# A change to a kernel

A Trainium2 kernel in raw Bass. Each change is traced through the code before it is run; then its result is given, and at the end why.

## The inputs

From the reference program:

~~~python
D_MODEL = 2048
BATCH = 1
SEQ = 512
DEPTH = 1
DEC_BATCH = 8
DEC_SEQ = 1
PAST_LEN = 4096
PAGE_SIZE = 128
GROUP_WIDTH = D_MODEL // 4
SSD_WIDTH = GROUP_WIDTH
SSD_HEAD_DIM = 64
SSD_HEADS = SSD_WIDTH // SSD_HEAD_DIM
SSD_GROUPS = 2
SSD_STATE = 64
SSD_CONV = 4
SSD_CHUNK = 128
XBC_WIDTH = SSD_WIDTH + 2 * SSD_GROUPS * SSD_STATE
S5_WIDTH = GROUP_WIDTH
S5_CH = 16
S5_GROUPS = S5_WIDTH // S5_CH
S5_STATE = 64
SC_WIDTH = GROUP_WIDTH
SC_CONV = 3
POOL_WIDTH = GROUP_WIDTH
POOL_WINDOWS = (2, 4, 8, 16)
POOL_GROUP = POOL_WIDTH // len(POOL_WINDOWS)
POOL_HIST = max(POOL_WINDOWS) - 1
N_MEM = 256
XA_HEADS = 4
XA_HEAD_DIM = D_MODEL // XA_HEADS
D_FF = 4 * D_MODEL
EPS = 1e-6
IN_SPLIT_SIZES = (SSD_WIDTH, XBC_WIDTH, SSD_HEADS, S5_WIDTH, SC_WIDTH, SC_WIDTH, SC_WIDTH, POOL_WIDTH)
IN_WIDTH = sum(IN_SPLIT_SIZES)
kernel_name = 'hymba_ssd_s5_conv_pool_step'
~~~

The reference program's inputs, by name, type and shape:

~~~text
x_prompt: float32 [1, 512, 2048]
x_sample: float32 [8, 1, 2048]
mem_prompt: float32 [1, 256, 2048]
state_ssd_conv: float32 [1, 8, 3, 768]
state_ssd: float32 [1, 8, 8, 64, 64]
state_s5_re: float32 [1, 8, 32, 64]
state_s5_im: float32 [1, 8, 32, 64]
state_sconv: float32 [1, 8, 2, 512]
state_pool: float32 [1, 8, 15, 512]
cache_mem_k: float32 [1, 8, 256, 4, 512]
cache_mem_v: float32 [1, 8, 256, 4, 512]
norm_mix_g: float32 [1, 2048]
w_in: float32 [1, 2048, 3848]
ssd_conv_w: float32 [1, 4, 768]
ssd_conv_b: float32 [1, 768]
ssd_dt_bias: float32 [1, 8]
ssd_a_log: float32 [1, 8]
ssd_d: float32 [1, 8]
s5_lam_re: float32 [1, 32, 64]
s5_lam_im: float32 [1, 32, 64]
s5_log_dt: float32 [1, 32]
s5_b_re: float32 [1, 32, 64, 16]
s5_b_im: float32 [1, 32, 64, 16]
s5_c_re: float32 [1, 32, 16, 64]
s5_c_im: float32 [1, 32, 16, 64]
s5_d: float32 [1, 512]
s5_w_glu: float32 [1, 512, 512]
s5_b_glu: float32 [1, 512]
sc_conv_w: float32 [1, 3, 512]
pool_w: float32 [1, 4, 128, 128]
pool_scale: float32 [1, 512]
mix_out_g: float32 [1, 2048]
w_out: float32 [1, 2048, 2048]
norm_xa_g: float32 [1, 2048]
norm_mem_g: float32 [1, 2048]
w_q: float32 [1, 2048, 2048]
w_k: float32 [1, 2048, 2048]
w_v: float32 [1, 2048, 2048]
w_o: float32 [1, 2048, 2048]
norm_mlp_g: float32 [1, 2048]
w_up: float32 [1, 2048, 8192]
w_down: float32 [1, 8192, 2048]
final_norm_g: float32 [2048]
~~~

## The kernel

This version passes the check below. Parts that the changes do not touch are left out, as marked.

~~~python
from contextlib import ExitStack
import numpy as np
import concourse.bass as bass
from concourse import mybir
from concourse.alu_op_type import AluOpType as ALU
F32 = mybir.dt.float32
F32R = mybir.dt.float32r
ACT = mybir.ActivationFunctionType
AX = mybir.AxisListType
P = 128
D = 2048
KT = D // P
SEQ = 512
# ... lines 14 to 19 stand in the diff
DFF = 4 * D
EPS = 1e-6
NH = 8
HD = 64
CH = 128
NC = SEQ // CH
NST = 16
# ... lines 27 to 43 left out
NCH = SEQ // LC
# ... lines 45 to 49 left out
FIRST = (0, 2, 1, 3)
# ... lines 51 to 75 left out
    def __call__(self, ins, sem=None):
        sem = sem or self.own
        ins.then_inc(sem, 1)
        self.n[sem] = self.n.get(sem, 0) + 1
        at = self.n[sem]
# ... lines 81 to 91 left out
def build(nc, io, consts_ap, outs):
# ... lines 93 to 95 left out
    xscr = nc.dram_tensor("xscr", [P, KT, TOK], F32, kind="Internal").ap()
# ... lines 97 to 102 left out
    R_H = base
    R_A = R_H + KT * TOK * 4
    R_B = R_A + 2 * KT * TOK * 4
    R_W = R_B + 2 * KT * TOK * 4
    R_S = R_W + 10 * 4096
    here = {"at": R_S}
    def at(name, shape, off, dt=F32):
        return nc.alloc_sbuf_tensor_at(name, shape, dt, offset=off)
    def small(name, shape, dt=F32):
        n = 4
        for s in shape[1:]:
            n *= s
        t = at(name, shape, here["at"], dt)
        here["at"] += (n + 31) // 32 * 32
        assert here["at"] <= 229344, here["at"]
        return t
    ctx = ExitStack()
    with ctx:
        def sem(name):
            return ctx.enter_context(nc.semaphore(name))
        h = at("h", [P, KT, TOK], R_H)
        xT = at("xT", [P, KT, TOK], R_H)
        y = at("y", [P, KT, TOK], R_H)
        LO = KT * TOK * 4
        xh = at("xh", [P, KT, TOK], R_A, F32R)
        xl = at("xl", [P, KT, TOK], R_A + LO, F32R)
# ... lines 129 to 139 left out
        raw = at("raw", [P, 2, 1024], R_W)
        whi = at("whi", [P, 4, 1024], R_W + 8192, F32R)
        wlo = at("wlo", [P, 4, 1024], R_W + 8192 + 16384, F32R)
        xnat = at("xnat", [P, 5, D], R_B)
        mnat = at("mnat", [P, 2, D], R_B + 32768)
        msq = at("msq", [P, D], R_B + 24576)
# ... lines 146 to 151 stand in the diff
        plnat = at("plnat", [NS * PH, GW], R_H + 16640 + 5120)
        memh = at("memh", [P, KT, NMEM], R_B, F32R)
        meml = at("meml", [P, KT, NMEM], R_B + 16384, F32R)
        dte = at("dte", [NH, 3, TOK], R_H + 16640)
# ... lines 156 to 175 left out
        turn = at("turn", [P, 2, NST, NCH], R_H + 23808)
# ... lines 177 to 224 left out
        idn = small("idn", [P, P])
        ones = small("ones", [P, P])
        causal = small("causal", [P, P])
        mks = small("mks", [P, 112])
        gains = small("gains", [P, 6, KT])
# ... lines 230 to 233 left out
        dtb = small("dtb", [NH, 4])
        rB = small("rB", [P, TOK])
        po = at("po", [P, XAD], here["at"])
        ssq = small("ssq", [P, TOK])
# ... lines 238 to 247 stand in the diff
        plS = small("plS", [P, 4, NS])
        h0 = small("h0", [P, 2, NST, NS])
        sde = small("sde", [NH, 8])
        scn = small("scn", [P, 4, 10])
        cvt = small("cvt", [P, 6, 11])
        plt = small("plt", [P, 4, 23])
        s5o = small("s5o", [P, 2, NS + 1, NST])
        rmem = small("rmem", [P, 8])
# ... lines 256 to 261 stand in the diff
        prs = small("prs", [NS, NMEM])
        selq = small("selq", [48, NS], F32R)
        ssc = small("ssc", [P, 2, NS])
        rT = small("rT", [P, 8])
# ... lines 266 to 269 left out
        aux = ctx.enter_context(nc.psum_tensor("aux", [P, 4, 512], F32))
        s = Signals()
        s.cst_in = sem("cst_in")
        s.gain_in = sem("gain_in")
# ... lines 274 to 284 left out
        s.xs_st = sem("xs_st")
        s.raw0 = sem("raw0")
        s.raw1 = sem("raw1")
        s.w_hi = sem("w_hi")
        s.w_lo = sem("w_lo")
        s.pe_unit = sem("pe_unit")
        s.tile_free = sem("tile_free")
        s.x_tr = sem("x_tr")
        s.x_ev = sem("x_ev")
        s.split_hi = sem("split_hi")
        s.split_lo = sem("split_lo")
        s.sq_done = sem("sq_done")
        s.ss_done = sem("ss_done")
# ... lines 298 to 305 stand in the diff
        s.st_ev = sem("st_ev")
# ... lines 307 to 313 stand in the diff
        s.s5_ask = sem("s5_ask")
        s.s5_mm = sem("s5_mm")
# ... lines 316 to 345 left out
        s.cst2_in = sem("cst2_in")
# ... lines 347 to 426 left out
        s.pool_own = sem("pool_own")
        raw_rdy = (s.raw0, s.raw1)
        x_in = (s.x_in0, s.x_in1, s.x_in2, s.x_in3)
# ... lines 430 to 436 left out
        def halves(t):
            return t.rearrange("p (a b) -> p a b", a=2)
# ... lines 439 to 463 left out
        ctx.enter_context(nc.allow_non_contiguous_dma(reason="small parameters and states"))
        block = ctx.enter_context(nc.Block())
# ... lines 466 to 479 stand in the diff
                                            C_U5 + P * (slot // 2):C_U5 + P * (slot // 2) + P]).then_inc(raw_rdy[pos % 2], 16)
            def load(T, slot, src, shape):
                sp.wait_ge(s.w_hi, 4 * T + (slot - 1))
                sp.wait_ge(s.w_lo, 4 * T + (slot - 1))
                dst = raw[:, slot % 2, :].rearrange("p (k n) -> p k n", n=shape)
                sp.dma_start(dst, src).then_inc(raw_rdy[slot % 2], 16)
# ... lines 486 to 490 left out
            def dma(out, in_, sm):
                sp.dma_start(out, in_).then_inc(sm, 16)
# ... lines 493 to 502 stand in the diff
            dma(dwt[:], kp(io["w_in"])[:, :, C_DT:C_DT + NH], s.cst2_in)
            dma(dtb[:, 0:1], io["ssd_dt_bias"].rearrange("(h a) -> h a", a=1), s.cst2_in)
            dma(dtb[:, 1:2], io["ssd_a_log"].rearrange("(h a) -> h a", a=1), s.cst2_in)
            with sp.Fori(1, 10) as p:
# ... lines 507 to 509 left out
            sp.wait_ge(s.s5_y, 4)
            for i in range(2):
                sp.dma_start(mnat[:, i, :], io["mem"][P * i:P * i + P, :]).then_inc(s.mem_in, 16)
# ... lines 513 to 521 left out
            def load_piece(hd, i):
                n = 16 * hd + i
                kv, b = i // NS, i % NS
                if n >= 4:
                    j = n - 4
                    if (j % 16) < NS:
                        sp.wait_ge(s.ss_ev, NS * (j // 16) + j % 16 + 1)
                    else:
                        sp.wait_ge(s.spv, 2 * (j // 16) + (j % 16 - NS) // 4 + 1)
                else:
                    sp.wait_ge(s.split_lo, 32 + 16)
                src = io["cache_k" if kv == 0 else "cache_v"][b].rearrange("(m p) n -> p m n", p=P)
                sp.dma_start(piece[:, n % 4, :, :], src[:, :, XAD * hd:XAD * hd + XAD]).then_inc(pc_in[n % 4], 16)
# ... lines 535 to 573 left out
            for c in range(4):
                sp.wait_ge(s.f_nat, taken(5 * c + 5, True))
                sp.wait_ge(s.f_dve, taken(5 * c + 5, False))
# ... lines 577 to 579 left out
            sp.wait_ge(s.out_st, 16 * N_OUT)
        @block.gpsimd
        def _(pool):
            step = Steps(pool, s.pool_own)
            def lo_unit(T, slot):
                pool.wait_ge(s.w_hi, 4 * T + slot + 1)
                pool.tensor_tensor(wlo[:, slot, :], raw[:, slot % 2, :], whi[:, slot, :].bitcast(F32),
                                   ALU.subtract).then_inc(s.w_lo, 1)
            def lo_first(pos):
                pool.wait_ge(s.w_hi, pos + 1)
                pool.tensor_tensor(wlo[:, FIRST[pos], :], raw[:, pos % 2, :], whi[:, FIRST[pos], :].bitcast(F32),
                                   ALU.subtract).then_inc(s.w_lo, 1)
# ... lines 592 to 605 stand in the diff
                    pool.wait_ge(s.s5_dv, 1)
                else:
# ... lines 608 to 623 left out
            for k in range(12):
                pool.wait_ge(s.oh_hi, k + 1)
                pool.tensor_tensor(ol[:, k, :], q[:, k, :], oh[:, k, :].bitcast(F32), ALU.subtract).then_inc(s.oh_lo, 1)
# ... lines 627 to 629 left out
        def _(act):
            step = Steps(act, s.act_own)
            def hi_units(first, last, T0=T_KV):
                for g in range(first, last):
# ... lines 634 to 636 left out
                    act.activation(whi[:, slot, :], raw[:, slot % 2, :], ACT.Copy).then_inc(s.w_hi, 1)
            def hi_first(pos):
                act.wait_ge(raw_rdy[pos % 2], 16 * (pos // 2 + 1))
                act.activation(whi[:, FIRST[pos], :], raw[:, pos % 2, :], ACT.Copy).then_inc(s.w_hi, 1)
            def hi_turn(T):
                hi_slots(T, range(4))
            def hi_slots(T, slots):
                for slot in slots:
                    act.wait_ge(raw_rdy[slot % 2], 32 * T + 16 * (slot // 2 + 1))
                    act.wait_ge(s.pe_unit, 4 * T + (slot - 3))
                    act.activation(whi[:, slot, :], raw[:, slot % 2, :], ACT.Copy).then_inc(s.w_hi, 1)
# ... lines 648 to 657 stand in the diff
                rows(20 + 16 * i, 16, io[g].rearrange("(i h) n -> i (h n)", h=2))
            rows(52, 24, io["ssd_conv_w"].rearrange("j (k p) -> (j k) p", p=P))
            rows(76, 6, io["ssd_conv_b"].rearrange("(k p) -> k p", p=P))
# ... lines 661 to 672 stand in the diff
                act.wait_ge(s.row_tr, 2)
                t = lin[:, 2, 0:106]
                for out, src in ((s5p[:, 5, :], t[:, 0:16]), (c4[:, 0, :], t[:, 16:20]),
                                 (s5p[:, 3:5, :].rearrange("p a b -> p (a b)"), t[:, 20:52]),
                                 (cvw[:].rearrange("p k j -> p j k"), t[:, 52:76].rearrange("p (j k) -> p j k", j=4)),
                                 (cvb[:], t[:, 76:82]),
# ... lines 679 to 701 stand in the diff
            def turned(t):
                return t.rearrange("p (j k) -> p k j", j=LC)
            def lanes(t):
                return t.rearrange("(g c) n -> c g n", c=16)
            def turn_u(f):
# ... lines 707 to 709 left out
                step(act.activation(turned(up[:, f % 2, 0:SEQ]), chunked(u5[:, f, 0:SEQ]), ACT.Copy))
                step(act.activation(up[:, f % 2, SEQ:TOK], u5[:, f, SEQ:TOK], ACT.Copy))
# ... lines 712 to 727 stand in the diff
            dma(scnat[:], io["state_sconv"], s.st_in)
            dma(plnat[:], io["state_pool"], s.st_in)
            act.wait_ge(s.s5_ask, 1)
            act.activation(s5p[:, 5, :], s5p[:, 5, :], ACT.Exp).then_inc(s.s5_act, 1)
            act.wait_ge(s.s5_ask, 2)
# ... lines 733 to 748 stand in the diff
            def s5_weights(f):
                act.wait_ge(s.s5_mm, mm_n(f, 1))
                for c in range(2):
                    act.activation(etw[:, c, :, :].rearrange("p a b -> p (a b)"), aux[:, c, :], ACT.Copy).then_inc(s.s5_ac, 1)
                act.wait_ge(s.s5_mm, mm_n(f, 2))
                act.wait_ge(s.fp_st, 16 * (f + 1))
                act.activation(fw[:], aux[:, 2, 0:P], ACT.Copy).then_inc(s.s5_ac, 1)
# ... lines 756 to 761 left out
            def s5_rows_out(f):
                if f >= 1:
                    act.wait_ge(s.ys_st, 144 * f)
                for i in range(2):
                    act.wait_ge(s.s5_mm, mm_n(f, 4 + i))
                    act.activation(yc[:, i:8:2, :], aux[:, 2 + i, 0:4 * NY].rearrange("p (a b) -> p a b", a=4),
                                   ACT.Copy).then_inc(s.s5_ac, 1)
# ... lines 769 to 782 left out
            def mem_rows(g):
                for k in range(4 * g, 4 * g + 4):
                    act.wait_ge(s.mem_tr, k + 1)
                    act.activation(memh[:, k, :], aux[:, k % 4, 0:NMEM], ACT.Copy,
                                   scale=gains[:, 3, k:k + 1]).then_inc(s.mem_hi, 1)
            def store_tile(t):
                act.wait_ge(s.tile_free, t + 1)
# ... lines 790 to 805 stand in the diff
                    if n == 51:
# ... lines 807 to 809 left out
                        act.activation(rmem[:, 2:4], rmem[:, 2:4], ACT.Sqrt).then_inc(s.mem_r, 1)
# ... lines 811 to 859 left out
            act.activation(cvt[:], xb[:, :, SEQ:SEQ + 11], ACT.Copy).then_inc(s.tails, 1)
# ... lines 861 to 910 left out
            def pool_tail(i):
                act.activation(plt[:, i, :], pu[:, i % 2, SEQ:PH + TOK], ACT.Copy).then_inc(s.tails, 1)
# ... lines 913 to 929 left out
            def norm_squares(j, ready, count):
                act.wait_ge(ready, count)
                for i in range(4):
                    act.wait_ge(s.ss_done, KT + 4 * j + max(i - 1, 0))
                    act.activation((sqt, hsq)[i % 2][:], y[:, 4 * NORM_ORDER[j] + i, :], ACT.Square).then_inc(s.sq_done, 1)
# ... lines 935 to 978 left out
            def mix_hi(k):
                act.activation(mixh[:, k, :], y[:, k, :], ACT.Copy).then_inc(s.split_hi, 1)
# ... lines 981 to 996 left out
            act.wait_ge(s.split_lo, KT + 8)
            dma(h[:, 8:16, :], xscr[:, 8:16, :], s.h_in)
            act.wait_ge(s.split_lo, KT + 12)
# ... lines 1000 to 1002 left out
            act.wait_ge(s.split_lo, 2 * KT)
# ... lines 1004 to 1016 left out
            def residual_pair(m, n, t, mo, g):
                for i in range(2):
                    act.wait_ge(s.tile_free, t + (i + 1))
                    act.wait_ge(s.ss_done, n + i)
                    src = flat(h)[:, bass.ds(TOK * (m + i), TOK)]
                    act.activation(flat(mo)[:, bass.ds(TOK * (m + i), TOK)], src, ACT.Copy,
                                   scale=gains[:, g, bass.ds(m + i, 1)]).then_inc(s.split_hi, 1)
                    act.activation(sqt[:], src, ACT.Square).then_inc(s.sq_done, 1)
# ... lines 1025 to 1036 left out
            def o_hi(first, last):
                for k in range(first, last):
                    act.activation(oh[:, k, :], q[:, k, :], ACT.Copy).then_inc(s.oh_hi, 1)
            for hd in range(XAH):
# ... lines 1041 to 1045 left out
                for tt in range(4):
# ... lines 1047 to 1050 left out
                    act.activation(pr[:], aux[:, 2, 0:NMEM], ACT.Exp, scale=SCALE,
                                   bias=smx[:, 1:2], accum_out=smx[:, 2:3]).then_inc(s.p_exp, 1)
# ... lines 1053 to 1063 left out
                act.activation(prs[:], aux[0:NS, 2, 0:NMEM], ACT.Exp, scale=SCALE, bias=smx[0:NS, 5:6],
                               accum_out=smx[0:NS, 6:7]).then_inc(s.sp_exp, 1)
# ... lines 1066 to 1070 left out
            for k in range(12, KT):
                act.wait_ge(s.o_ev, k + 1)
                act.activation(oh[:, k, 0:SEQ], q[:, k, 0:SEQ], ACT.Copy).then_inc(s.oh_hi, 1)
            act.wait_ge(s.so_ev, XAH)
            act.activation(oh[:, 12:KT, SEQ:TOK], q[:, 12:KT, SEQ:TOK], ACT.Copy).then_inc(s.oh_hi, 1)
# ... lines 1076 to 1079 left out
            def up_pair(c, p):
                hi_turn(16 * c + p + (T_MLP + 1))
                for i in range(2):
                    act.wait_ge(s.tile_free, 32 * c + 2 * p + (O_MLP + i + 1))
                    step(act.activation(hsq[:], upr[:], ACT.Square), s.up_sq)
                    act.activation(fh[:, bass.ds(2 * p + i, 1), :], hsq[:], ACT.Copy).then_inc(s.hid_hi, 1)
# ... lines 1086 to 1099 left out
            def last_pair(p):
                for i in range(2):
                    act.wait_ge(s.tile_free, 2 * p + (O_MLP + 32 * (N_CHUNK - 1) + 16 + i + 1))
                    act.wait_ge(s.ss_done, 2 * p + (4 * KT + i))
                    act.activation(sqt[:], flat(h)[:, bass.ds(TOK * (2 * p + i), TOK)], ACT.Square).then_inc(s.sq_done, 1)
# ... lines 1105 to 1108 left out
            act.wait_ge(s.inv_done, 8)
            act.activation(rT[:, 0:5], rT[:, 0:5], ACT.Sqrt).then_inc(s.r_ready, 1)
            act.wait_ge(s.r_ready, 8)
            for m, (c, t) in enumerate(turned_units):
                if by_act(m):
                    n = P if t < 4 else NS
                    act.wait_ge(s.f_tr, m + 1)
                    act.activation(ynat[0:n, t, 512 * c:512 * c + 512], turned_bank(m)[0:n, :], ACT.Copy,
                                   scale=rT[0:n, t:t + 1]).then_inc(s.f_nat, 1)
        @block.tensor
        def _(pe):
            step = Steps(pe, s.pe_own)
            def out_unit(T, i, half, t, hi, lo, ready, order):
# ... lines 1122 to 1124 left out
                pe.wait_ge(s.w_lo, 4 * T + slot + 1)
# ... lines 1126 to 1142 left out
            def token_sums(n, count):
                pe.wait_ge(s.ss_done, count)
# ... lines 1145 to 1147 left out
                mm.then_inc(s.stat_mm, 1)
            def token_spread(n):
                pe.wait_ge(s.r_ready, n + 1)
# ... lines 1151 to 1154 left out
                mm.then_inc(s.stat_mm, 1)
            def statistics(n, count, bank):
                pe.wait_ge(s.ss_done, count)
                for f in range(2):
                    mm = pe.matmul(aux[:, bank + f, 0:HALF], ones[:], ssq[:, HALF * f:HALF * f + HALF],
                                   start=True, stop=True)
                mm.then_inc(s.stat_mm, 1)
            pe.wait_ge(s.cst_in, 16)
            pe.wait_ge(s.gain_in, 16 * 8)
            pe.transpose(lin[:, 0, 0:96], grow[:], idn[0:96, 0:96]).then_inc(s.row_tr, 1)
# ... lines 1165 to 1181 stand in the diff
                    pe.wait_ge(s.w_lo, 2)
                if kk == 8:
                    pe.wait_ge(s.w_lo, 4)
                if kk >= 0:
                    pe.wait_ge(s.split_lo, kk + 1)
                    for i in range(2):
# ... lines 1188 to 1190 left out
                        for part, (w, m) in enumerate(((wh, xh), (wh, xl), (wl, xh))):
                            for f in range(2):
                                mm = pe.matmul(lin[:, 2 * i + f, 0:HALF], w, m[:, kk, HALF * f:HALF * f + HALF],
                                               start=(kk == 0 and part == 0), stop=(kk == KT - 1 and part == 2))
                        if kk == 7 and i == 0:
# ... lines 1196 to 1209 stand in the diff
                pe.wait_ge(s.pool_own, 1 + 6 * (f + 1))
                pe.wait_ge(s.s5_dv, dv_n(f, 1))
# ... lines 1212 to 1249 left out
            def kv_units(first, last):
                for g in range(first, last):
# ... lines 1252 to 1255 left out
                    pe.wait_ge(s.w_lo, 4 * T_KV + g + 1)
                    for j in range(2):
                        kk = 2 * u + j
# ... lines 1259 to 1264 left out
            def keys(hd):
                pe.wait_ge(s.kh_in, 16 * hd + 16)
                if hd == 0:
                    pe.wait_ge(s.inv_done, 6)
# ... lines 1269 to 1275 left out
            def o_part(i, half, first, last):
                slot = i + 2 * half
                if first % 8 == 0:
                    pe.wait_ge(s.w_lo, 4 * T_O + slot + 1)
# ... lines 1280 to 1298 left out
            def attention(hd):
# ... lines 1300 to 1388 left out
                else:
                    keys(hd + 1)
# ... lines 1391 to 1400 stand in the diff
                pe.transpose(aux[:, 0, 144 + 16 * i:160 + 16 * i], scnat[:, P * i:P * i + P], idn[0:16, 0:16])
            for i in range(4):
                pe.matmul(aux[:, 0, 208 + 8 * i:216 + 8 * i], plnat[:, P * i:P * i + P],
                          mks[0:NS * PH, 16 + 8 * i:24 + 8 * i], start=True, stop=True)
            for c in range(2):
                for st in range(NST):
                    mm = pe.transpose(aux[:, 1, 128 * c + 8 * st:128 * c + 8 * st + 8],
# ... lines 1408 to 1414 stand in the diff
                    mm = pe.transpose(aux[:, c, P * f:P * f + P], cexp[:, c, f, :, :].rearrange("p a b -> p (a b)"), idn[:])
            mm.then_inc(s.s5_mm, 1)
# ... lines 1417 to 1594 left out
            def final_sums():
                pe.wait_ge(s.ss_done, 5 * KT)
# ... lines 1597 to 1599 left out
                mm.then_inc(s.stat_mm, 1)
# ... lines 1601 to 1617 left out
        def _(v):
            step = Steps(v, s.dve_own)
            def tt(out, a, b, op, sm=None):
                step(v.tensor_tensor(out, a, b, op), sm)
            def ts(out, a, s1, s2=None, op0=ALU.mult, op1=None, sm=None):
                if op1 is None:
                    step(v.tensor_scalar(out, a, s1, None, op0), sm)
                else:
                    step(v.tensor_scalar(out, a, s1, s2, op0, op1), sm)
            def stt(out, a, sc, b, op0, op1, sm=None):
                step(v.scalar_tensor_tensor(out=out, in0=a, scalar=sc, in1=b, op0=op0, op1=op1), sm)
            def cp(out, a, sm=None):
                step(v.tensor_copy(out, a), sm)
            def inverse(n, width, bank):
                v.wait_ge(s.stat_mm, stat_n(n))
                ts(halves(rB[:]), aux[:, bank:bank + 2, 0:HALF], 1.0 / width, EPS, ALU.mult, ALU.add)
                step(v.reciprocal(rB[:], rB[:]), s.inv_done)
            def token_inverse(n):
                v.wait_ge(s.stat_mm, stat_n(n))
                ts(rT[:, 0:4], aux[:, 3, 64:68], 1.0 / GW, EPS, ALU.mult, ALU.add)
# ... lines 1638 to 1658 stand in the diff
                    out = u5[:, t, :]
                elif t < 6:
                    out = (sqt[:], ssq[:])[t % 2]
                else:
                    if t >= 8:
                        v.wait_ge(pj[t % 2], 16 * ((t - 4) // 2))
                    out = stg[:, t % 2, :]
                tt(halves(out), lin_tile(t % 2), halves(rB[:]), ALU.mult, s.tile_free)
            evict_u(0)
            evict_u(1)
            step(v.memset(uc[:].rearrange("p a b -> p (a b)"), 0.0), s.pair_ev)
            step(v.memset(hc[:].rearrange("p a b c -> p (a b c)"), 0.0))
# ... lines 1671 to 1676 stand in the diff
            for k in range(9):
                ts(ang[:, 3, k, :], sm[:, 1, :], float(2 ** k))
# ... lines 1679 to 1698 left out
            tt(sm[:, 5, :], sm[:, 5, :], sm[:, 2, :], ALU.mult)
            tt(sm[:, 6, :], s5p[:, 2, :], lr, ALU.mult)
# ... lines 1701 to 1707 stand in the diff
            for (x1, x2, op), out in (((fr, fi, ALU.subtract), 0), ((fi, fr, ALU.add), 1)):
                tt(btmp[:, 0, :, :], br, x1, ALU.mult)
                tt(btmp[:, 1, :, :], bi, x2, ALU.mult)
                tt(b2[:, out, :, :], btmp[:, 0, :, :], btmp[:, 1, :, :], op)
                for hh in range(2):
                    ts(bexp[:, out, :, hh, :], b2[:, out, :, :], mks[:, 2 + hh:3 + hh])
# ... lines 1714 to 1722 stand in the diff
                for k in range(steps):
                    n = 1 << k
                    c = ang[:, 2, k0 + k, :].unsqueeze(2).to_broadcast([P, NST, n])
                    sn = ang[:, 1, k0 + k, :].unsqueeze(2).to_broadcast([P, NST, n])
                    r, i = tabl[:, 0, :, 0:n], tabl[:, 1, :, 0:n]
                    t = etmp[:, :, 0:n]
                    tt(tabl[:, 0, :, n:2 * n], r, c, ALU.mult)
                    tt(t, i, sn, ALU.mult)
                    tt(tabl[:, 0, :, n:2 * n], tabl[:, 0, :, n:2 * n], t, ALU.subtract)
                    tt(tabl[:, 1, :, n:2 * n], r, sn, ALU.mult)
                    tt(t, i, c, ALU.mult)
                    tt(tabl[:, 1, :, n:2 * n], tabl[:, 1, :, n:2 * n], t, ALU.add)
# ... lines 1735 to 1750 left out
                tt(t, i, pr_, ALU.mult)
                tt(apow[:, 1, :, n:2 * n], apow[:, 1, :, n:2 * n], t, ALU.add)
# ... lines 1753 to 1761 stand in the diff
            cp(scS[:].rearrange("p a b -> p (a b)"), aux[:, 0, 144:208])
            cp(plS[:].rearrange("p a b -> p (a b)"), aux[:, 0, 208:240])
            cp(h0[:].rearrange("p c a b -> p (c a b)"), aux[:, 1, 0:256], s.st_ev)
            v.wait_ge(s.s5_mm, 1)
            for hh in range(2):
                r = slice(64 * hh, 64 * hh + 64)
                src = aux[r, 0:2, :].rearrange("p c (i h k) -> p c i h k", h=2, k=16)[:, :, :, hh, :]
                cp(c2[r, :, :, :], src, s.s5_dv if hh else None)
# ... lines 1770 to 1781 stand in the diff
                tt(o0, xr, zr, ALU.mult)
# ... lines 1783 to 1826 left out
            def s5_y(f):
                v.wait_ge(s.y5_in, 16 * f + 16)
                jk, kj = "p (j k) -> p k j", "p (k j) -> p k j"
                stt(y[:, 4 + f, 0:SEQ].rearrange(kj, j=LC), u5[:, f, 0:SEQ].rearrange(kj, j=LC), c4[:, 1, f:f + 1],
                    y5[:, 0:SEQ].rearrange(jk, j=LC), ALU.mult, ALU.add)
                stt(y[:, 4 + f, SEQ:TOK], u5[:, f, SEQ:TOK], c4[:, 1, f:f + 1], y5[:, SEQ:TOK],
# ... lines 1833 to 1839 stand in the diff
                    v.wait_ge(s.mem_hi, k + 1)
                    stt(meml[:, k, :], aux[:, k % 4, 0:NMEM], gains[:, 3, k:k + 1], memh[:, k, :].bitcast(F32),
                        ALU.mult, ALU.subtract, s.mem_lo)
# ... lines 1843 to 1852 left out
            def softplus(part):
# ... lines 1854 to 1866 left out
                if part == 3:
                    tt(dt, dt, z, ALU.mult)
                    ts(dtr[:], dtr[:], 0.0, None, ALU.max)
# ... lines 1870 to 1875 stand in the diff
                    s5_weights(S5_C.index(n - 1) + 1)
# ... lines 1877 to 1932 left out
            src = aux[:, 0, 0:128].rearrange("p (c j h) -> p c j h", c=NC, j=4)
# ... lines 1934 to 1950 left out
            def pool_rows(i, w):
# ... lines 1952 to 1956 left out
                src, dst = u, a
                for d in range(i + 1):
                    sh, lo = 1 << d, PH - (w - (2 << d))
                    tt(dst[:, lo:n], src[:, lo:n], src[:, lo - sh:n - sh], ALU.add)
                    src, dst = dst, (b if dst is a else a)
# ... lines 1962 to 1978 left out
            def norm_sum(j):
                if j > 0:
                    v.wait_ge(s.stat_mm, stat_n(j))
                for i in range(4):
                    v.wait_ge(s.sq_done, KT + 4 * j + i + 1)
# ... lines 1984 to 1987 left out
            def norm_apply(j):
                v.wait_ge(s.stat_mm, stat_n(j + 1) + 1)
# ... lines 1990 to 2059 left out
            v.wait_ge(s.y_mm, NH + 1)
# ... lines 2061 to 2065 left out
            def mix_lo(n):
                k = OUT_ORDER[n]
                v.wait_ge(s.split_hi, KT + n + 1)
# ... lines 2069 to 2088 left out
            def residual_pair(T, m, n, lo, g, done=(2, 4), final=False):
                for i in range(2):
# ... lines 2091 to 2094 left out
                    if lo is not None:
                        v.wait_ge(s.split_hi, n + (i + 1))
# ... lines 2097 to 2116 left out
            def split_samples(hd):
                src = q[:, 4 * hd:4 * hd + 4, SEQ:TOK].unsqueeze(2).to_broadcast([P, 4, 2, NS])
# ... lines 2119 to 2268 left out
def kernel(**inputs):
# ... lines 2270 to 2272 left out
    arrays, io = {}, {}
    for name, shape in _IN.items():
        a = np.ascontiguousarray(inputs[name]).reshape(shape)
        arrays["in_" + name] = a
        io[_SHORT.get(name, name)] = nc.dram_tensor("in_" + name, shape, mybir.dt.from_np(a.dtype), kind="ExternalInput").ap()
# ... lines 2278 to 2283 left out
~~~

## The check

Each version is built for the chip and then run in the instruction-level simulator with its race detector on. The run must end, and the outputs must be finite and agree with the reference within bounds. A version can fail by a data race, a semaphore race, a deadlock, NaN or inf, wrong values, a read of memory that it has not written, or a refusal by the build. The simulator fills memory that was never written with NaN and refuses most reads of bytes that still belong to an earlier tile. The race detector takes semaphore waits and drains, with what follows from them, as order. Queue order serves between TensorE's matmuls and transposes, except in the row-tile case below; on another engine it does not order a compute instruction's write after an earlier compute instruction's read, whatever the distance. It also counts as data races, when nothing orders them, two engines on one PSUM bank and 32-partition quadrant, reads included; two matmuls from different row tiles of one tiling mode into one bank and quadrant; and two Pool instructions in which different Q7 cores both read or both write the same 16 partitions, the cores being counted from each operand's start partition. A wait on an engine's compute instruction covers its earlier compute instructions. Most reads of SBUF or PSUM bytes last written under another tensor's name are refused, padding included.

## Change 1, to the kernel above

~~~diff
--- before.py
+++ after.py
@@ -14,6 +14,7 @@
 NS = 8
 TOK = SEQ + NS
 HALF = TOK // 2
+LAST = SEQ - HALF - P
 NMEM = 256
 GW = 512
 GT = GW // P
@@ -146,6 +147,9 @@
         grow = at("grow", [6 * KT, P], R_B + 57344)
         prow = at("prow", [106, P], R_B + 57344 + 512)
         pair2 = at("pair2", [20, 2], R_B + 57344 + 1024)
+        xsq = at("xsq", [P, 2, 512], R_B + 41088)
+        xsr = at("xsr", [P, 4, 512], R_B + 45184)
+        dw32 = at("dw32", [P, KT, 32], R_B + 63712)
         s5nat = at("s5nat", [NS, 2, D], R_H)
         cvnat = at("cvnat", [24, 768], R_H + 16640)
         scnat = at("scnat", [16, GW], R_H + 16640 + 3072)
@@ -238,10 +242,9 @@
         SQT = here["at"]
         sqt = small("sqt", [P, TOK])
         upr = at("upr", [P, TOK], here["at"])
+        dtp = at("dtp", [P, TOK], here["at"])
         dtr = small("dtr", [NH, TOK])
         dwt = small("dwt", [P, KT, NH])
-        dwh = small("dwh", [P, KT, NH], F32R)
-        dwl = small("dwl", [P, KT, NH], F32R)
         DEAD = here["at"]
         convS = small("convS", [P, 6, 24])
         scS = small("scS", [P, 4, 16])
@@ -256,6 +259,7 @@
         s5p = small("s5p", [P, 8, NST])
         smx = small("smx", [P, 16])
         hsq = at("hsq", [P, TOK], here["at"])
+        xss = at("xss", [P, 5, 4], here["at"])
         xrow = at("xrow", [40, 384], here["at"])
         yrow = at("yrow", [NS, GW], here["at"])
         pr = small("pr", [P, NMEM])
@@ -298,8 +302,7 @@
         s.stat_mm = sem("stat_mm")
         s.inv_done = sem("inv_done")
         s.r_ready = sem("r_ready")
-        s.dt_hi = sem("dt_hi")
-        s.dt_lo = sem("dt_lo")
+        s.dt_w = sem("dt_w")
         s.dt_mm = sem("dt_mm")
         s.dt_ev = sem("dt_ev")
         s.st_tr = sem("st_tr")
@@ -307,7 +310,7 @@
         s.mem_tr = sem("mem_tr")
         s.mem_hi = sem("mem_hi")
         s.mem_lo = sem("mem_lo")
-        s.mem_sq = sem("mem_sq")
+        s.row_sq = sem("row_sq")
         s.mem_inv = sem("mem_inv")
         s.mem_r = sem("mem_r")
         s.s5_act = sem("s5_act")
@@ -466,14 +469,17 @@
         @block.sync
         def _(sp):
             def load_tokens(c):
-                sp.dma_start(xnat[:, 0:4, 512 * c:512 * c + 512],
-                             io["x_prompt"].rearrange("(t p) n -> p t n", p=P)[:, :, 512 * c:512 * c + 512]).then_inc(x_in[c], 16)
+                w = slice(512 * c, 512 * c + 512)
+                sp.dma_start(xnat[:, 0:2, w], io["x_prompt"][0:2 * P, w].rearrange("(t p) n -> p t n", p=P)).then_inc(x_in[c], 16)
+                sp.dma_start(xnat[:, 2, w], io["x_prompt"][HALF:HALF + P, w]).then_inc(x_in[c], 16)
+                sp.dma_start(xnat[0:LAST, 3, w], io["x_prompt"][HALF + P:SEQ, w]).then_inc(x_in[c], 16)
             load_tokens(0)
-            sp.dma_start(xnat[0:NS, 4, :], io["x_sample"]).then_inc(x_in[0], 16)
+            sp.dma_start(xnat[0:4, 4, :], io["x_prompt"][2 * P:HALF, :]).then_inc(x_in[0], 16)
+            sp.dma_start(xnat[32:32 + NS, 4, :], io["x_sample"]).then_inc(x_in[0], 16)
             def load_first(pos):
                 if pos >= 2:
                     sp.wait_ge(s.w_hi, pos - 1)
-                    sp.wait_ge(s.w_lo, pos - 1)
+                    sp.wait_ge(s.w_lo, 2)
                 slot = FIRST[pos]
                 sp.dma_start(raw[:, pos % 2, :].rearrange("p (k n) -> p k n", n=P),
                              kp(io["w_in"])[:, 8 * (slot % 2):8 * (slot % 2) + 8,
@@ -493,10 +499,10 @@
             load_first(0)
             load_first(1)
             load_tokens(1)
+            load_tokens(2)
+            load_tokens(3)
             load_first(2)
             load_first(3)
-            load_tokens(2)
-            load_tokens(3)
             dma(ones[:], consts_ap[:, 128:256], s.cst2_in)
             dma(causal[:], consts_ap[:, 256:384], s.cst2_in)
             dma(mks[:], consts_ap[:, 384:496], s.cst2_in)
@@ -592,14 +598,9 @@
             def lo_turn(T):
                 for slot in range(4):
                     lo_unit(T, slot)
-            step(pool.memset(ssq[:], 0.0))
-            lo_first(0)
-            lo_first(1)
-            for k in range(KT):
-                pool.wait_ge(s.sq_done, k + 1)
-                step(pool.tensor_tensor(ssq[:], ssq[:], sqt[:], ALU.add), s.ss_done)
-                if k < 2:
-                    lo_first(2 + k)
+            step(pool.memset(dw32[:].rearrange("p k n -> p (k n)"), 0.0))
+            for pos in (0, 2, 3):
+                lo_first(pos)
             def input_weights(f):
                 w = slice(4 * f, 4 * f + 4)
                 if f == 0:
@@ -648,10 +649,10 @@
             def dma(out, in_, sm):
                 act.dma_start(out, in_).then_inc(sm, 16)
             dma(idn[:], consts_ap[:, 0:128], s.cst_in)
+            dma(pair2[0:16, :], io["s5_log_dt"].rearrange("(i h) -> i h", h=2), s.gain_in)
+            dma(pair2[16:20, :], io["ssd_d"].rearrange("(i h) -> i h", h=2), s.gain_in)
             for i, g in enumerate(("norm_mix_g", "mix_out_g", "norm_xa_g", "norm_mem_g", "norm_mlp_g", "final_norm_g")):
                 dma(grow[KT * i:KT * i + KT, :], io[g].rearrange("(k p) -> k p", p=P), s.gain_in)
-            dma(pair2[0:16, :], io["s5_log_dt"].rearrange("(i h) -> i h", h=2), s.gain_in)
-            dma(pair2[16:20, :], io["ssd_d"].rearrange("(i h) -> i h", h=2), s.gain_in)
             def rows(at_, n, src):
                 dma(prow[at_:at_ + n, :], src, s.par_in)
             for i, g in enumerate(("s5_lam_re", "s5_lam_im")):
@@ -661,12 +662,21 @@
             rows(82, 12, io["sc_conv_w"].rearrange("j (k p) -> (j k) p", p=P))
             for i, g in enumerate(("s5_d", "s5_b_glu", "pool_scale")):
                 rows(94 + 4 * i, 4, io[g].rearrange("(k p) -> k p", p=P))
-            def split_tile(n, k, src, g):
-                act.activation(mov[n // KT][:, k, :], src, ACT.Copy, scale=gains[:, g, k:k + 1]).then_inc(s.split_hi, 1)
-                if n >= 1:
-                    act.wait_ge(s.ss_done, n)
-                act.activation(sqt[:], src, ACT.Square).then_inc(s.sq_done, 1)
-            mov = {0: xh}
+            def x_hi(k):
+                act.wait_ge(s.x_ev, k + 1)
+                act.activation(xh[:, k, :], xT[:, k, :], ACT.Copy, scale=gains[:, 0, k:k + 1]).then_inc(s.split_hi, 1)
+            def x_squares(m):
+                c, t = m // 4, m % 4
+                w, n = slice(512 * c, 512 * c + 512), (LAST if t == 3 else P)
+                if t == 0:
+                    act.wait_ge(x_in[c], 16 * (5 if c == 0 else 3))
+                if m >= 2:
+                    act.wait_ge(s.sq_done, m - 1)
+                act.activation(xsq[0:n, m % 2, :], xnat[0:n, t, w], ACT.Square,
+                               accum_out=xss[0:n, t, c:c + 1]).then_inc(s.sq_done, 1)
+                if t == 3:
+                    for r in (slice(0, 4), slice(32, 32 + NS)):
+                        act.activation(xsr[r, c, :], xnat[r, 4, w], ACT.Square, accum_out=xss[r, 4, c:c + 1]).then_inc(s.row_sq, 1)
             act.wait_ge(s.row_tr, 1)
             step(act.activation(gains[:].rearrange("p a b -> p (a b)"), lin[:, 0, 0:96], ACT.Copy))
             def parameters():
@@ -679,23 +689,30 @@
                                  (scw[:].rearrange("p k j -> p j k"), t[:, 82:94].rearrange("p (j k) -> p j k", j=3)),
                                  (c4[:, 1:4, :].rearrange("p a b -> p (a b)"), t[:, 94:106])):
                     act.activation(out, src, ACT.Copy).then_inc(s.par_ev, 1)
-            parameters()
-            for k in range(KT):
-                for pos in ((0, 1), (2,), (3,))[k] if k < 3 else ():
-                    hi_first(pos)
-                if k == 12:
-                    act.wait_ge(s.cst2_in, 96)
-                    act.activation(dwh[:], dwt[:], ACT.Copy).then_inc(s.dt_hi, 1)
-                act.wait_ge(s.x_ev, k + 1)
-                split_tile(k, k, xT[:, k, :], 0)
-            act.wait_ge(s.x_ev, KT)
-            dma(xscr, xT[:], s.xs_st)
             def root(n):
                 act.wait_ge(s.inv_done, n + 1)
-                t = rT[:, 0:5] if 1 <= n <= 4 else rB[:]
+                t = rT[:, 0:5] if n <= 4 else rB[:]
                 act.activation(t, t, ACT.Sqrt).then_inc(s.r_ready, 1)
-            hi_slots(1, (0,))
-            root(0)
+            hi_first(0)
+            hi_first(1)
+            for k in range(KT):
+                x_hi(k)
+                if k == 0:
+                    parameters()
+                if 1 <= k <= 8:
+                    x_squares(2 * k - 2)
+                    x_squares(2 * k - 1)
+                if k in (4, 5):
+                    hi_first(k - 2)
+                if k % 4 == 3 and k < 15:
+                    act.wait_ge(s.x_ev, k + 1)
+                    dma(xscr[:, k - 3:k + 1, :], xT[:, k - 3:k + 1, :], s.xs_st)
+                if k == 11:
+                    root(0)
+                if k == 13:
+                    hi_slots(1, (0,))
+            act.wait_ge(s.x_ev, KT)
+            dma(xscr[:, 12:16, :], xT[:, 12:16, :], s.xs_st)
             hi_slots(1, (1, 2, 3))
             def chunked(t):
                 return t.rearrange("p (k j) -> p k j", j=LC)
@@ -712,16 +729,19 @@
                 dma(su[f], up[:, f % 2, :], s.su_st)
             turn_u(0)
             turn_u(1)
+            hi_slots(2, (0,))
             act.wait_ge(s.pair_ev, 2)
             dma(fpad.rearrange("f p n -> p f n")[:, :, 0:112], uc[:].rearrange("p a b -> p (a b)")[:, 0:448].rearrange("p (f n) -> p f n", f=4), s.fp_st)
             act.wait_ge(s.x_tr, KT)
+            act.wait_ge(s.sq_done, KT)
+            act.wait_ge(s.row_sq, 8)
             for i, g in enumerate(("s5_b_re", "s5_b_im")):
                 dma(bnat[:, i, :, :], io[g].rearrange("(i h) n k -> (h n) i k", h=2), s.s5_in)
             for i, g in enumerate(("s5_c_re", "s5_c_im")):
                 dma(cnat[:, i, :, :], io[g].rearrange("(f g) k n -> (g k) f n", f=4), s.s5_in)
-            act.wait_ge(s.xs_st, 16)
-            act.wait_ge(s.ss_done, KT)
-            act.wait_ge(s.split_lo, KT)
+            hi_slots(2, (1,))
+            act.wait_ge(s.xs_st, 64)
+            act.wait_ge(s.dt_mm, 1)
             for i, g in enumerate(("state_s5_re", "state_s5_im")):
                 dma(s5nat[:, i, :], io[g], s.st_in)
             dma(cvnat[:], io["state_ssd_conv"], s.st_in)
@@ -733,16 +753,20 @@
             act.activation(s5p[:, 0, :], sm[:, 0, :], ACT.Exp).then_inc(s.s5_act, 1)
             for i in range(3):
                 act.activation(sm[:, 10 + i, :], sm[:, 0, :], ACT.Exp, scale=float(2 << i)).then_inc(s.s5_act, 1)
+            hi_slots(2, (2,))
             act.wait_ge(s.s5_ask, 3)
             act.activation(ang[:, 1, :, :], ang[:, 0, :, :], ACT.Sin).then_inc(s.s5_act, 1)
             act.activation(ang[:, 2, :, :], ang[:, 0, :, :], ACT.Sin, scale=0.5).then_inc(s.s5_act, 1)
-            hi_turn(2)
             turn_u(2)
+            hi_slots(2, (3,))
             turn_u(3)
+            hi_slots(3, (0,))
             act.wait_ge(s.su_st, 64)
             act.wait_ge(s.fp_st, 16)
             su2 = su.rearrange("f p n -> (f p) n")
             for i in range(LC):
+                if i == 4:
+                    hi_slots(3, (1,))
                 dma(uc[16 * i:16 * i + 16, :, 0:NCH], lanes(su2)[:, :, NCH * (LC - 1 - i):NCH * (LC - i)], s.uc_in)
             dma(uc[112:128, :, NCH + 1:NY], lanes(su2)[:, :, SEQ:TOK], s.uc_in)
             dma(uc[0:16, :, NY:NU], lanes(su2)[:, :, SEQ:TOK], s.uc_in)
@@ -790,16 +814,17 @@
                 src = stg[:, t % 2, :] if t >= 6 else (sqt[:], ssq[:])[t % 2]
                 dma(uscr[in_row(t):in_row(t) + P, :], src, pj[t % 2])
             def hi_s5(T):
-                for slot in range(4):
+                for slot in range(2 if T == 3 else 0, 4):
                     n = 4 * (T - 2) + slot
                     hi_slots(T, (slot,))
-                    if n % 2 == 1:
+                    if n % 2 == 1 or n == 6:
                         store_tile(2 + (n - 1) // 2)
                     s5_act(n - 3)
                     if n == 48:
                         act.wait_ge(s.mem_in, 32)
+                        step.n[s.row_sq] = 8
                         for i in range(2):
-                            step(act.activation(msq[:], mnat[:, i, :], ACT.Square, accum_out=rmem[:, i:i + 1]), s.mem_sq)
+                            step(act.activation(msq[:], mnat[:, i, :], ACT.Square, accum_out=rmem[:, i:i + 1]), s.row_sq)
                         mem_rows(0)
                     if n == 50:
                         mem_rows(1)
@@ -1165,17 +1190,29 @@
             for k in range(KT + 2):
                 if k < KT:
                     if k % 4 == 0:
-                        pe.wait_ge(x_in[k // 4], 16 if k else 32)
+                        pe.wait_ge(x_in[k // 4], 48 if k else 80)
                     if k == 2:
                         pe.wait_ge(s.par_in, 16 * N_ROWS)
                         pe.wait_ge(s.pair_ev, 1)
                         pe.transpose(lin[:, 2, 0:106], prow[:], idn[0:106, 0:106]).then_inc(s.row_tr, 1)
                     if k >= 2:
-                        pe.wait_ge(s.x_ev, k - 1)
-                    b = 2 * (k % 2)
-                    for i in range(4):
-                        pe.transpose(aux[:, b, P * i:P * i + P], xnat[:, i, P * k:P * k + P], idn[:])
-                    pe.transpose(aux[:, b + 1, 0:NS], xnat[0:NS, 4, P * k:P * k + P], idn[0:NS, 0:NS]).then_inc(s.x_tr, 1)
+                        pe.wait_ge(s.split_lo, k - 1)
+                    b, w = 2 * (k % 2), slice(P * k, P * k + P)
+                    pe.transpose(aux[:, b, 0:P], xnat[:, 0, w], idn[:])
+                    pe.transpose(aux[:, b, P:2 * P], xnat[:, 1, w], idn[:])
+                    pe.transpose(aux[:, b, 2 * P:HALF], xnat[0:4, 4, w], idn[0:4, 0:4])
+                    pe.transpose(aux[:, b + 1, 0:P], xnat[:, 2, w], idn[:])
+                    pe.transpose(aux[:, b + 1, P:P + LAST], xnat[0:LAST, 3, w], idn[0:LAST, 0:LAST])
+                    pe.transpose(aux[:, b + 1, P + LAST:HALF], xnat[32:32 + NS, 4, w], idn[32:32 + NS, 32:32 + NS]).then_inc(s.x_tr, 1)
+                if k == KT:
+                    pe.wait_ge(s.r_ready, 1)
+                    pe.wait_ge(s.split_lo, KT - 1)
+                    for o, r, t in ((aux[:, 0, 0:P], slice(0, P), 0), (aux[:, 0, P:2 * P], slice(0, P), 1),
+                                    (aux[:, 0, 2 * P:HALF], slice(0, 4), 4), (aux[:, 1, 0:P], slice(0, P), 2),
+                                    (aux[:, 1, P:P + LAST], slice(0, LAST), 3),
+                                    (aux[:, 1, P + LAST:HALF], slice(32, 32 + NS), 4)):
+                        mm = pe.matmul(o, rT[r, t:t + 1].to_broadcast([r.stop - r.start, P]), idn[r, r], start=True, stop=True)
+                    mm.then_inc(s.stat_mm, 1)
                 kk = k - 2
                 if kk == 0:
                     pe.wait_ge(s.par_ev, 7)
@@ -1196,14 +1233,13 @@
                             mm.then_inc(s.pe_unit, 1)
                         if kk == 15:
                             mm.then_inc(s.pe_unit, i + 1)
-            pe.wait_ge(s.cst2_in, 96)
-            statistics(0, KT, 2)
-            pe.wait_ge(s.dt_lo, 1)
-            for kk in range(KT):
-                for n, (w, m) in enumerate(((dwh, xh), (dwh, xl), (dwl, xh))):
-                    for f in range(2):
-                        mm = pe.matmul(aux[0:NH, f, 0:HALF], w[:, kk, :], m[:, kk, HALF * f:HALF * f + HALF],
-                                       start=(kk == 0 and n == 0), stop=(kk == KT - 1 and n == 2))
+            pe.wait_ge(s.dt_w, 1)
+            for i in range(4):
+                for f in range(2):
+                    for j in range(4):
+                        kk = 4 * i + j
+                        mm = pe.matmul(aux[32 * j:32 * j + 32, 2 + f, 0:HALF], dw32[:, kk, :], xT[:, kk, HALF * f:HALF * f + HALF],
+                                       start=(i == 0), stop=(i == 3))
             mm.then_inc(s.dt_mm, 1)
             pair(1, 2, xh, xl)
             def s5_weights(f):
@@ -1391,10 +1427,15 @@
                 sample_values(1)
             def w_in_unit(n):
                 out_unit(2 + n // 4, n // 2 % 2, n % 2, 4 + n // 2, xh, xl, None, range(KT))
-            for n in range(4):
+            w_in_unit(0)
+            pe.wait_ge(s.dt_ev, 1)
+            pe.wait_ge(s.cst2_in, 96)
+            for f in range(2):
+                mm = pe.matmul(aux[0:NH, 2 + f, 0:HALF], mks[:, 4:12], dtp[:, HALF * f:HALF * f + HALF], start=True, stop=True)
+            mm.then_inc(s.dt_mm, 1)
+            for n in range(1, 4):
                 w_in_unit(n)
             pe.wait_ge(s.st_in, 80)
-            pe.wait_ge(s.dt_ev, 1)
             for i in range(6):
                 pe.transpose(aux[:, 0, 24 * i:24 * i + 24], cvnat[:, P * i:P * i + P], idn[0:24, 0:24])
             for i in range(4):
@@ -1408,7 +1449,7 @@
                                       s5nat[:, c, P * st:P * st + P], idn[0:NS, 0:NS])
             mm.then_inc(s.st_tr, 1)
             pe.wait_ge(s.s5_ask, 4)
-            pe.wait_ge(s.inv_done, 1)
+            pe.wait_ge(s.dt_ev, 2)
             pe.wait_ge(s.st_ev, 1)
             for c in range(2):
                 for f in range(4):
@@ -1638,21 +1679,32 @@
                 ts(rT[0:NS, 4:5], aux[0:NS, 3, 68:69], 1.0 / GW, EPS, ALU.mult, ALU.add)
                 step(v.reciprocal(rT[:, 0:5], rT[:, 0:5]), s.inv_done)
             v.wait_ge(s.gain_in, 16 * 8)
+            step(v.memset(xss[:].rearrange("p t c -> p (t c)"), 0.0))
             cp(prow[0:20, :].rearrange("r (h n) -> r h n", h=2), pair2[:].unsqueeze(2).to_broadcast([20, 2, 64]), s.pair_ev)
+            v.wait_ge(s.w_hi, 2)
+            v.tensor_tensor(wlo[:, FIRST[1], :], raw[:, 1, :], whi[:, FIRST[1], :].bitcast(F32), ALU.subtract).then_inc(s.w_lo, 1)
+            def x_bank(k):
+                return aux[:, 2 * (k % 2):2 * (k % 2) + 2, 0:HALF]
             for k in range(KT + 1):
                 if k < KT:
                     v.wait_ge(s.x_tr, k + 1)
-                    cp(xT[:, k, 0:SEQ], aux[:, 2 * (k % 2), :])
-                    cp(xT[:, k, SEQ:TOK], aux[:, 2 * (k % 2) + 1, 0:NS], s.x_ev)
+                    cp(halves(xT[:, k, :]), x_bank(k), s.x_ev)
                 if k >= 1:
                     v.wait_ge(s.split_hi, k)
-                    stt(xl[:, k - 1, :], xT[:, k - 1, :], gains[:, 0, k - 1:k], xh[:, k - 1, :].bitcast(F32),
+                    stt(halves(xl[:, k - 1, :]), x_bank(k - 1), gains[:, 0, k - 1:k], halves(xh[:, k - 1, :].bitcast(F32)),
                         ALU.mult, ALU.subtract, s.split_lo)
-            step.n[s.ss_done] = KT
-            v.wait_ge(s.dt_hi, 1)
-            tt(dwl[:], dwt[:], dwh[:].bitcast(F32), ALU.subtract, s.dt_lo)
-            inverse(0, D, 2)
-            v.wait_ge(s.r_ready, 1)
+                if k == 9:
+                    v.wait_ge(s.sq_done, KT)
+                    v.wait_ge(s.row_sq, 8)
+                    step(v.tensor_reduce(rT[:, 0:5], xss[:], AX.X, ALU.add))
+                    ts(rT[:, 0:5], rT[:, 0:5], 1.0 / D, EPS, ALU.mult, ALU.add)
+                    step(v.reciprocal(rT[:, 0:5], rT[:, 0:5]), s.inv_done)
+                if k == 12:
+                    v.wait_ge(s.cst2_in, 96)
+                    v.wait_ge(s.pool_own, 1)
+                    tt(dw32[:, :, 0:NH], dwt[:], gains[:, 0, :].unsqueeze(2).to_broadcast([P, KT, NH]), ALU.mult, s.dt_w)
+            v.wait_ge(s.stat_mm, 1)
+            cp(halves(rB[:]), aux[:, 0:2, 0:HALF])
             def evict_u(t):
                 v.wait_ge(s.pe_unit, 2 * t + 2)
                 if t < 4:
@@ -1671,6 +1723,9 @@
             v.wait_ge(s.cst2_in, 96)
             v.wait_ge(s.par_ev, 7)
             step(v.tensor_copy(sm[:, 23, :], s5p[:, 5, :]), s.s5_ask)
+            v.wait_ge(s.dt_mm, 1)
+            cp(halves(dtp[:]), aux[:, 2:4, 0:HALF], s.dt_ev)
+            evict_u(2)
             v.wait_ge(s.s5_act, 1)
             tt(sm[:, 0, :], s5p[:, 3, :], s5p[:, 5, :], ALU.mult, s.s5_ask)
             tt(sm[:, 1, :], s5p[:, 4, :], s5p[:, 5, :], ALU.mult)
@@ -1701,7 +1756,7 @@
             tt(sm[:, 7, :], sm[:, 4, :], li, ALU.mult)
             tt(sm[:, 6, :], sm[:, 6, :], sm[:, 7, :], ALU.subtract)
             tt(sm[:, 6, :], sm[:, 6, :], sm[:, 2, :], ALU.mult)
-            evict_u(2)
+            evict_u(3)
             v.wait_ge(s.s5_in, 64)
             fr, fi = (sm[:, i, :].unsqueeze(2).to_broadcast([P, NST, 16]) for i in (5, 6))
             br, bi = bnat[:, 0, :, :], bnat[:, 1, :, :]
@@ -1714,9 +1769,9 @@
             for c in range(2):
                 ts(cexp[:, c, :, :, :], cnat[:, c, :, :].unsqueeze(2).to_broadcast([P, 4, 2, 64]), -1.0 if c else 1.0,
                    sm=s.s5_ask if c else None)
-            evict_u(3)
-            v.wait_ge(s.dt_mm, 1)
-            tt(halves(dtr[:]), aux[0:NH, 0:2, 0:HALF], halves(rB[0:NH, :]), ALU.mult, s.dt_ev)
+            v.wait_ge(s.dt_mm, 2)
+            tt(halves(dtr[:]), aux[0:NH, 2:4, 0:HALF], halves(rB[0:NH, :]), ALU.mult, s.dt_ev)
+            evict_u(4)
             def doubling(tabl, k0, steps):
                 step(v.memset(tabl[:, 0, :, 0:1], 1.0))
                 step(v.memset(tabl[:, 1, :, 0:1], 0.0))
@@ -1753,9 +1808,6 @@
             for i in range(2):
                 cp(apow[:, i, :, LC], sm[:, 17 + i, :])
             cp(s5p[:, 6, :], sm[:, 12, :])
-            v.wait_ge(s.xs_st, 16)
-            doubling(turn, 3, 6)
-            evict_u(4)
             evict_u(5)
             v.wait_ge(s.st_tr, 1)
             cp(convS[:].rearrange("p a b -> p (a b)"), aux[:, 0, 0:144])
@@ -1770,12 +1822,13 @@
             so = s5o[:, :, 0:NS, :].rearrange("p c b i -> p c i b")
             sa, st_ = (s5p[:, 1 + i, :].unsqueeze(2).to_broadcast([P, NST, NS]) for i in range(2))
             t = etmp[:, :, 0:NS]
-            tt(so[:, 0], h0[:, 0, :, :], sa, ALU.mult)
-            tt(t, h0[:, 1, :, :], st_, ALU.mult)
-            tt(so[:, 0], so[:, 0], t, ALU.subtract)
-            tt(so[:, 1], h0[:, 0, :, :], st_, ALU.mult)
-            tt(t, h0[:, 1, :, :], sa, ALU.mult)
-            tt(so[:, 1], so[:, 1], t, ALU.add)
+            def state_steps():
+                tt(so[:, 0], h0[:, 0, :, :], sa, ALU.mult)
+                tt(t, h0[:, 1, :, :], st_, ALU.mult)
+                tt(so[:, 0], so[:, 0], t, ALU.subtract)
+                tt(so[:, 1], h0[:, 0, :, :], st_, ALU.mult)
+                tt(t, h0[:, 1, :, :], sa, ALU.mult)
+                tt(so[:, 1], so[:, 1], t, ALU.add)
             def product(out, x, z, shape, m, signs, sm):
                 (xr, xi), (zr, zi) = x, z
                 o0, o1 = out
@@ -1833,7 +1886,7 @@
                     ALU.mult, ALU.add, s.s5_y)
             def mem_rows(g):
                 if g == 0:
-                    v.wait_ge(s.mem_sq, 2)
+                    v.wait_ge(s.row_sq, 10)
                     ts(rmem[:, 2:4], rmem[:, 0:2], 1.0 / D, EPS, ALU.mult, ALU.add)
                     step(v.reciprocal(rmem[:, 2:4], rmem[:, 2:4]), s.mem_inv)
                 for k in range(4 * g, 4 * g + 4):
@@ -1870,6 +1923,11 @@
                     stt(dtr[:], dt, 2.0, dtr[:], ALU.mult, ALU.add)
             s5_weights(0)
             for n in range(4, 52):
+                if n == 5:
+                    v.wait_ge(s.xs_st, 64)
+                    doubling(turn, 3, 6)
+                if n == 8:
+                    state_steps()
                 if n in S5_B:
                     s5_states(S5_B.index(n))
                 if n - 1 in S5_C[0:3]:
~~~

### Trace

**1. The hunks in diff order.**
- `LAST` is 512-260-128 = 124.
- New `xsq`, `xsr`, `dw32` in region B.
- `dtp` is placed at `here["at"]`; `dwh`/`dwl` are removed; `xss` shares the `hsq`/`pr` offset.
- Semaphores: `dt_hi`/`dt_lo` become `dt_w`, and `mem_sq` becomes `row_sq`.
- SP: tokens come in a half-aligned layout, three DMAs per chunk plus two row sets. The first weight loads wait `w_lo` 2.
- Pool: a memset of `dw32` and `lo_first` for 0, 2, 3. The `ssq` sum loop goes.
- ACT: `x_hi`, `x_squares`, `root(0)` on `rT`, `xscr` in four DMAs, weight slots spread out, `hi_s5` from slot 2 at T=3.
- PE: six transposes per k, spread matmuls into aux 0/1, dt matmuls in aux 2/3 over four column tiles, then a fold.
- DVE: slot 2 of `wlo`, PSUM-sourced `xl`, `rT` statistics, `dw32`, moved evictions, `turn` and state steps. `step.n[s.ss_done] = KT` goes.

**2. Token layout and counts.** Chunk 0 gets three DMAs plus two, so 80; the others get 48. PE waits `48 if k else 80`, and `x_squares` waits `16 * (5 if c == 0 else 3)`. Bank b holds 128+128+4 = 260 tokens, and bank b+1 holds 128+124+8 = 260. The sample rows sit at partitions 32..39 with `idn[32:40, 32:40]`, so both operands start at 32.

**3. Row tiles in one bank?** The K=4 transpose at row 0 goes only to bank b, and the K=8 transpose at row 32 only to bank b+1. For every k the same bank parity gets the same small tile, and the spread matmuls keep this in aux 0 and 1. Later `s5nat` transposes use row 0 in aux 1, after row 32 was used there. PE has by then passed `wait_ge(s.dt_ev, 1)`, which DVE raises after `wait_ge(s.stat_mm, 1)`, so the earlier matmul has completed.

**4. PSUM reuse in the x loop.** At k=2 PE writes aux 0/1 after `split_lo` 1, the `xl` instruction for tile 0 and the last reader. At k=9 it waits for 8, whose last instruction read tile 7, in banks 2/3. At k=16 it waits for 15, which covers tile 14. DVE reaches that `xl` after `x_tr` k, already issued by PE, and after `split_hi`. No cycle: ACT's `parameters()` after `x_hi(0)` waits `row_tr` 2, which PE issues at k=2 before its `split_lo` wait.

**5. Two engines increment `w_lo`.** Pool gives position 0 and DVE position 1. Could Pool's position 2 meet the wait for 2 early? It needs `w_hi` 3, hence `raw_rdy[0]` 32, hence `load_first(2)`, which itself waits `w_lo` 2. The first two increments are therefore fixed. `raw[:, 0]` and `raw[:, 1]` are overwritten only after both readers.

**6. Statistics.** `xss` is memset before DVE raises `x_ev`, and ACT's first `x_squares` follows `x_ev` 2. At k=1 it does m=0,1; at k=4, m=6,7; at k=8, m=14,15. `xsq` slots are reused after `sq_done` m-1. DVE at k=9 waits `sq_done` 16 and `row_sq` 8; it had already raised `x_ev` 9, enough for ACT's k=8 work. `root(0)` follows at k=11 and needs `inv_done` 1. PE waits `r_ready` 1 at k=16. Unused rows hold zero plus EPS, which is finite. No cycle.

**7. The dt path.** `dw32` takes 2048 bytes from 63712 to 65760, inside the 66560 of region B. Who else lies there is in omitted lines. Pool zeroes it, and DVE waits `pool_own` 1 before writing columns 0..7. PE waits `dt_w`. Four column tiles write disjoint quadrants, each quadrant's first matmul having `start`, with aux 2/3 last read before `split_lo` 16. `dtp` shares bytes with `dtr`, and `dtr` is written after `dt_mm` 2, PE's last read. Reads of `dtr` then see bytes under its own name. Whether `mks[:, 4:12]` holds the folding pattern is in omitted lines.

**8. State loads and `turn` over xT.** ACT waits `xs_st` 64 and `dt_mm` 1 before `s5nat` overwrites `xT`; the four stores give 64. DVE waits `xs_st` 64 before `turn`, after `dt_mm`.

**9. The slot schedule.** `hi_slots(3, (0,))` needs `pe_unit` 9, given by `w_in_unit(0)`, ahead of PE's `dt_ev` wait. Slot 1 needs 10, from `w_in_unit(1)`. `hi_s5(3)` starts at n=6, storing tile 4, and n=7 stores tile 5: the old n=5 store merely moves. The `s5_act(1)` and `s5_act(2)` calls vanish; their body is omitted. `mem_rows` waits `row_sq` 10, and ACT sets its count to 8 first.

**10. What went with the removed Pool loop?** It held `step(pool.tensor_tensor(ssq[:], ssq[:], sqt[:], ALU.add), s.ss_done)`, sixteen increments of `ss_done`. The removed DVE line `step.n[s.ss_done] = KT` shows DVE continued from 16. Do the new squares restore them? `x_squares` increments `sq_done` and `row_sq` only; the DVE reduction uses its own semaphore and then `inv_done`. No added line increments `ss_done`.

Who still waits on the old base? `norm_squares`, unchanged, has `act.wait_ge(s.ss_done, KT + 4 * j + max(i - 1, 0))`. For j=0 the waits are 16, 16, 17, 18. `final_sums` still waits `5 * KT` = 80, and `last_pair` waits `4 * KT + i`.

**11. Can DVE supply the sixteen first?** `norm_sum(0)` does `v.wait_ge(s.sq_done, KT + 4 * j + i + 1)`, so 17 before its first add. `sq_done` stands at 16 after the input squares, and the 17th comes from `norm_squares(0)`, i=0. That instruction waits `ss_done` 16, which is at 0. ACT waits for DVE and DVE for ACT. The increment inside `norm_sum` is in omitted lines, but the old numbering leaves no room for another source: i=2 waits 17, one above the Pool's 16, and the final total is 80 = 16 + 4*16.

**12. Weighing.** The input phase closes on its printed waits; the overlap of `dw32` with omitted tensors and the contents of `mks` stay open. The missing sixteen `ss_done` increments do not depend on schedule: ACT should stop at the first normalisation of the mixer outputs, DVE at `sq_done` 17, and PE later for sums. The forecast is a deadlock, ahead of any comparison of outputs.

Verdict before the run: it deadlocks (chance of passing: 5 in 100).

### Result

The version deadlocked.

~~~text
DeadlockException: Deadlock detected!
simulate(): machine quiescent with 46 timeline(s) still parked — deadlock:
  core 0 I-1249: parked on SemWait { wait: SyncWait { sync_type: semaphore, id: 116, ant_name: Some("w_hi"), wait_mode: sem_ge_reg, wait_value: None, wait_reg: Some("Pool_tmp_1246") }, receive_overhead_ns: 35 }
  core 0 I-13062: parked on SemWait { wait: SyncWait { sync_type: semaphore, id: 124, ant_name: Some("sq_done"), wait_mode: sem_ge_imm, wait_value: Some(17), wait_reg: None }, receive_overhead_ns: 7 }
  core 0 I-2108: parked on SemWait { wait: SyncWait { sync_type: semaphore, id: 125, ant_name: Some("ss_done"), wait_mode: sem_ge_imm, wait_value: Some(16), wait_reg: None }, receive_overhead_ns: 8 }
  core 0 I-461: parked on SemWait { wait: SyncWait { sync_type: semaphore, id: 116, ant_name: Some("w_hi"), wait_mode: sem_ge_reg, wait_value: None, wait_reg: Some("SP_tmp_458") }, receive_overhead_ns: 0 }
  core 0 I-6979: parked on SemWait { wait: SyncWait { sync_type: semaphore, id: 125, ant_name: Some("ss_done"), wait_mode: sem_ge_imm, wait_value: Some(20), wait_reg: None }, receive_overhead_ns: 29 }
[cut]
~~~

## Trying a fix

Steps 10 and 11 found this: `ss_done` parked at 16 is `norm_squares(0)`, `sq_done` at 17 is `norm_sum(0)`, and `ss_done` at 20 is likely PE's sums; the message is cut. Sixteen increments must return; the `xss` reduction supplies them, with DVE's base restored.

~~~diff
--- before.py
+++ after.py
@@ -1697,5 +1697,7 @@
                     v.wait_ge(s.sq_done, KT)
                     v.wait_ge(s.row_sq, 8)
-                    step(v.tensor_reduce(rT[:, 0:5], xss[:], AX.X, ALU.add))
+                    v.tensor_reduce(rT[:, 0:5], xss[:], AX.X, ALU.add).then_inc(s.ss_done, KT)
+                    v.wait_ge(s.ss_done, KT)
+                    step.n[s.ss_done] = KT
                     ts(rT[:, 0:5], rT[:, 0:5], 1.0 / D, EPS, ALU.mult, ALU.add)
                     step(v.reciprocal(rT[:, 0:5], rT[:, 0:5]), s.inv_done)
~~~

`ss_done` stands at 16 after the reduction, so ACT's 16 and 16 pass, DVE gets `sq_done` 17, and its own count continues from 16 towards 80. All increments now come from DVE, and the wait also orders `hsq` after the last read of `xss`. An increment above one has a precedent in `mm.then_inc(s.pe_unit, i + 1)`. The main risk is a hidden second fault: omitted overlaps with `dw32`, the `mks` columns, or unseen waits on `dt_ev`. Chance of passing: 77 in 100.

The patched version passed the check.

The patched version passed, so the sixteen increments were what was missing; it was not run on a chip. The patch cures the fault and gives up nothing of the change: the reduction still orders itself before `ts`, now through `ss_done`, and adds one less to DVE's own count. That all increments now come from DVE rests partly on left-out lines, as does PE's wait for 20. The pass covers the forecast's risks for the check only.

## Why change 1 failed

The rule comes from the code and the message: a `wait_ge` passes only if increments that do not themselves depend on it reach its value. Before the change the Pool loop supplied them, behind only the input squares and the first weight units, and `step.n[s.ss_done] = KT` let DVE count on from there. A chip would hang as well: the Trainium skill's page "Debugging Trainium Hangs" names an unsatisfiable set of semaphore waits as a usual cause. Not run there.

The trace in hindsight. The forecast was right. Steps 10 and 11 decided it, and they hold: the removed increments, no added source, then the pair of waits that hold each other. The numbers that decide agree with the printed waits and with the message; only for `last_pair` did step 10 leave a term out, since its wait is `2 * p + (4 * KT + i)`.

Step 11 inferred from the numbering what the left-out part of `norm_sum` adds, and the pass of the patched version agrees. Step 7 left open who else uses the bytes of `dw32` and what `mks[:, 4:12]` holds. The failing run never reached a comparison, but the patched version keeps those lines, which settles both for the check. The omitted body of `s5_act` in step 9 is covered in the same way.

To carry over. When a change removes a block that increments a counting semaphore, list every wait left on that semaphore with its base number, and find the line that now supplies the missing increments, or lower the waits and tallies to match. A removed line that set a tally, such as `step.n[s.ss_done] = KT`, points to such a base.
